# A change to a kernel

A Trainium2 kernel in raw Bass. Each change is traced through the code before it is run; then its result is given, and at the end why.

## The inputs

From the reference program:

~~~python
D_MODEL = 1024
BATCH = 1
SEQ = 512
DEPTH = 2
DEC_BATCH = 1
DEC_SEQ = 32
PAST_LEN = 1024
CHUNK = 64
N_MIXERS = 2
N_SB_LAYERS = (DEPTH + N_MIXERS - 1) // N_MIXERS
N_RW_LAYERS = DEPTH // N_MIXERS
SB_HEADS = 16
SB_HEAD_DIM = D_MODEL // SB_HEADS
Q_BLOCK = 128
RW_HEAD_DIM = 64
RW_HEADS = D_MODEL // RW_HEAD_DIM
RW_DECAY_LORA = max(32, int(round(1.8 * D_MODEL ** 0.5 / 32)) * 32)
RW_AAA_LORA = max(32, int(round(1.8 * D_MODEL ** 0.5 / 32)) * 32)
RW_MV_LORA = max(32, int(round(1.3 * D_MODEL ** 0.5 / 32)) * 32)
RW_GATE_LORA = max(32, int(round(0.6 * D_MODEL ** 0.8 / 32)) * 32)
RW_GN_EPS = 64e-5
N_MEM = 256
XA_HEADS = 4
XA_HEAD_DIM = D_MODEL // XA_HEADS
FFN_HIDDEN = ((8 * D_MODEL // 3 + 255) // 256) * 256
NORM_EPS = 1e-6
kernel_name = 'hybrid_stickbreak_rwkv7_stream'
~~~

The reference program's inputs, by name, type and shape:

~~~text
x_prompt: float32 [1, 512, 1024]
x_sample: float32 [1, 32, 1024]
mem_prompt: float32 [1, 256, 1024]
cache_sb_k: float32 [1, 1, 1024, 16, 64]
cache_sb_v: float32 [1, 1, 1024, 16, 64]
state_rwkv_wkv: float32 [1, 1, 16, 64, 64]
state_rwkv_shift: float32 [1, 1, 1024]
cache_mem_k: float32 [2, 1, 256, 4, 256]
cache_mem_v: float32 [2, 1, 256, 4, 256]
norm_mix: float32 [2, 1024]
norm_xattn: float32 [2, 1024]
norm_ffn: float32 [2, 1024]
norm_mem: float32 [2, 1024]
norm_final: float32 [1024]
sb_w_qkv: float32 [1, 1024, 3072]
sb_w_o: float32 [1, 1024, 1024]
rw_mu: float32 [1, 6, 1024]
rw_w_r: float32 [1, 1024, 1024]
rw_w_k: float32 [1, 1024, 1024]
rw_w_v: float32 [1, 1024, 1024]
rw_w_o: float32 [1, 1024, 1024]
rw_w0: float32 [1, 1024]
rw_w1: float32 [1, 1024, 64]
rw_w2: float32 [1, 64, 1024]
rw_a0: float32 [1, 1024]
rw_a1: float32 [1, 1024, 64]
rw_a2: float32 [1, 64, 1024]
rw_v0: float32 [0, 1024]
rw_v1: float32 [0, 1024, 32]
rw_v2: float32 [0, 32, 1024]
rw_g1: float32 [1, 1024, 160]
rw_g2: float32 [1, 160, 1024]
rw_k_k: float32 [1, 1024]
rw_k_a: float32 [1, 1024]
rw_r_k: float32 [1, 16, 64]
rw_lnx_w: float32 [1, 1024]
rw_lnx_b: float32 [1, 1024]
xa_w_q: float32 [2, 1024, 1024]
xa_w_kv: float32 [2, 1024, 2048]
xa_w_o: float32 [2, 1024, 1024]
ffn_w_gate_up: float32 [2, 1024, 5632]
ffn_w_down: float32 [2, 2816, 1024]
~~~

## The kernel

This version passes the check below. Parts that the changes do not touch are left out, as marked.

~~~python
from contextlib import ExitStack, contextmanager
import numpy as np
import concourse.bass as bass
from concourse import mybir
F32 = mybir.dt.float32
F32R = mybir.dt.float32r
I32 = mybir.dt.int32
BF16 = mybir.dt.bfloat16
ALU = mybir.AluOpType
ACT = mybir.ActivationFunctionType
AX_X = mybir.AxisListType.X
P = 128
D = 1024
KT = D // P
SEQ = 512
DEC = 32
T = SEQ + DEC
# ... lines 18 to 24 left out
FT = FF // P
DEPTH = 2
# ... lines 27 to 29 left out
REGION = KT * T
RING = 4
UNIT_KT = 8
# ... lines 33 to 37 left out
PRIMED = 1
# ... lines 39 to 54 left out
        self.base, self.splits, self.emptied = c.rounds, c.splits, list(c.emptied)
# ... lines 56 to 62 left out
def done(c, job, u, it=0):
    return c.unit_done[u % RING], it * job.rounds + (job.base + u // RING + 1)
def out_of(c, job, u, it=0):
# ... lines 66 to 73 left out
    def __init__(self, c, high, low, k=KT, t=T, high_at=0):
        self.high = c.region(high, k, t, high_at, F32R)
        self.full, self.low = c.region(low, k, t), c.region(low, k, t, dtype=F32R)
class Core:
    def __init__(self, nc, ctx, ins, outs):
# ... lines 79 to 83 left out
        self.high, self.high_r = self.aliased("weights_high", [P, 2, UNIT_KT, P])
# ... lines 85 to 92 left out
        self.slot_emptied = [nc.alloc_semaphore(f"slot_emptied{s}") for s in range(RING)]
# ... lines 94 to 96 left out
        self.emptied = [PRIMED] * RING
        self.jobs = []
# ... lines 99 to 122 left out
    def tile(self, name, shape, dtype=F32):
        return self.ctx.enter_context(self.nc.sbuf_tensor(name, shape, dtype))
# ... lines 125 to 128 left out
    def flat(self, r, n, at=0, dtype=F32):
        a = r * REGION + at
        if (a, n, dtype) not in self.views:
            name = f"words_{a}_{n}" + ("_r" if dtype == F32R else "")
            self.views[a, n, dtype] = self.nc.alloc_sbuf_tensor_at(name, [P, n], dtype, offset=self.base + 4 * a, align_bytes=4)
        return self.views[a, n, dtype][:]
def take_high(c, high, full):
    return c.nc.vector.tensor_scalar(high, full, 1.0, None, ALU.mult)
def take_low(c, low, full, high):
    return c.nc.vector.tensor_tensor(low, full, high.bitcast(F32), ALU.subtract)
# ... lines 139 to 155 left out
def multiply_unit(c, pe, job, it, u, x_ready=None, beside=None):
    nc, s, q = c.nc, u % RING, job.slot(u)
    w = job.tokens // 2 if job.tokens > 512 else job.tokens
    if job.parts:
        pe.wait_ge(c.weights_split[s], it * job.rounds + (job.splits + u // RING + 1))
    else:
        pe.wait_ge(c.weights_landed[s], it * (16 * job.rounds) + 16 * (job.base + u // RING + 1))
    if job.ready and u in job.ready:
        pe.wait_ge(*job.ready[u])
    if job.opens(u):
        pe.wait_ge(c.slot_emptied[q], it * len(job.closing(q)) + (job.emptied[q] + job.before(q, u)))
    if job.parts:
        high, low = c.high_r[:, s % 2], c.ring_r[:, s]
        x_high, x_low = job.parts(u)
        passes = [(high, x_high), (high, x_low), (low, x_high)]
    else:
        passes = [(c.ring[0:job.kp, s, :, 0:job.m(u)], job.moving(u))]
    n = job.kt(u)
    for k in range(n):
        if x_ready:
            pe.wait_ge(x_ready, k + 1)
        for h in range(job.tokens // w):
            for i, (weights, x) in enumerate(passes):
                last = nc.tensor.matmul(
                    c.psum[0:job.m(u), job.bank(q) + h, 0:w], weights[:, k, :], x[:, k, h * w:(h + 1) * w],
                    start=job.opens(u) and k == 0 and i == 0,
                    stop=job.closes(u) and k == n - 1 and i == len(passes) - 1)
        if beside:
            beside(k)
    last.then_inc(c.unit_done[s], 1)
def multiply_units(c, pe, job, norm=None):
# ... lines 187 to 191 left out
def split_unit(c, dve, job, it, u):
    s, n = u % RING, job.kt(u)
    full, low, high = c.ring[:, s, 0:n, :], c.ring_r[:, s, 0:n, :], c.high_r[:, s % 2, 0:n, :]
# ... lines 195 to 199 left out
    split = it * job.rounds + (job.splits + u // RING + 1)
# ... lines 201 to 228 left out
class Split:
    def __init__(self, c, name, full, high, low):
        self.c, self.full, self.high_part, self.low_part = c, full, high, low
        self.high, self.low = c.sem(name + "_high"), c.sem(name + "_low")
    def scalar(self, act):
        for k in range(KT):
            self.c.nc.scalar.activation(self.high_part[:, k, :], self.full[:, k, :], ACT.Copy).then_inc(self.high, 1)
    def vector(self, dve):
        for k in range(KT):
            dve.wait_ge(self.high, k + 1)
            take_low(self.c, self.low_part[:, k, :], self.full[:, k, :], self.high_part[:, k, :]).then_inc(self.low, 1)
# ... lines 240 to 248 left out
class Follow:
# ... lines 250 to 255 left out
        self.high, self.low = c.sem(name + "_high"), c.sem(name + "_low")
# ... lines 257 to 260 left out
        u, it = self.closing(k)
# ... lines 262 to 264 left out
    def scalar(self, act, k):
        nc = self.c.nc
        act.wait_ge(*out_of(self.c, self.job, *self.closing(k)))
        if self.high_part is not None:
            nc.scalar.activation(self.high_part[:, k, :], self.x[:, k, :], ACT.Identity, scale=self.gain[:, k:k + 1]).then_inc(self.high, 1)
        if k >= 3:
            act.wait_ge(self.totalled, k - 2)
        nc.scalar.activation(self.sq[k % 2] if k else self.total, self.x[:, k, :], ACT.Square).then_inc(self.squared, 1)
    def take_low(self, dve, k):
        dve.wait_ge(self.high, k + 1)
        self.c.nc.vector.scalar_tensor_tensor(out=self.low_part[:, k, :], in0=self.x[:, k, :], scalar=self.gain[:, k:k + 1],
                                              in1=self.high_part[:, k, :].bitcast(F32), op0=ALU.mult, op1=ALU.subtract).then_inc(self.low, 1)
# ... lines 277 to 282 left out
    def tensor(self, pe):
        c = self.c
        pe.wait_ge(self.totalled, KT - 1)
        for b in range(2):
            last = c.nc.tensor.matmul(c.psum[:, 6 + b, 0:HALF], c.ones[:], self.total[:, b * HALF:(b + 1) * HALF], start=True, stop=True)
        last.then_inc(self.summed, 1)
# ... lines 289 to 303 left out
        self.high, self.low = c.sem(name + "_high"), c.sem(name + "_low")
# ... lines 305 to 307 left out
    def scalar(self, act):
        nc = self.c.nc
        for k in range(KT + 1):
            if k < KT:
                if k >= 4:
                    act.wait_ge(self.summed, k - 3)
                nc.scalar.activation(self.sq[:, k % 4, :], self.x[:, k, :], ACT.Square).then_inc(self.squared, 1)
            if k >= 1:
                act.wait_ge(self.gained, k)
                nc.scalar.activation(self.parts.high[:, k - 1, :], self.parts.full[:, k - 1, :], ACT.Copy).then_inc(self.high, 1)
        act.wait_ge(self.meaned, 1)
        nc.scalar.activation(self.root, self.root, ACT.Sqrt).then_inc(self.rooted, 1)
    def tensor(self, pe):
        c = self.c
        for k in range(KT):
            pe.wait_ge(self.squared, k + 1)
            for b in range(self.nb):
                last = c.nc.tensor.matmul(c.psum[:, 6 + b, 0:self.w], c.ones[:], self.sq[:, k % 4, b * self.w:(b + 1) * self.w],
                                          start=k == 0, stop=k == KT - 1)
            last.then_inc(self.summed, 1)
    def vector(self, dve):
        for k in range(KT + 2):
            if k < KT:
                self.c.nc.vector.tensor_scalar(self.parts.full[:, k, :], self.x[:, k, :], self.gain[:, k:k + 1], None,
                                               ALU.mult).then_inc(self.gained, 1)
            j = k - 2
            if j >= 0:
                dve.wait_ge(self.high, j + 1)
                take_low(self.c, self.parts.low[:, j, :], self.parts.full[:, j, :], self.parts.high[:, j, :]).then_inc(self.low, 1)
# ... lines 337 to 345 left out
def project(c, job, nxt, by_vector, by_scalar, beside=None, norm=None, by_pool=None, starts=None):
# ... lines 347 to 394 left out
def scaled_to(c, dst, norm, scale=1.0):
# ... lines 396 to 496 left out
    for t, rows, base in ((stack[0], ROWS_A, 0), (stack[1], ROWS_B, P)):
        at = 0
# ... lines 499 to 506 left out
def turn_vectors(c, stack, landed):
    nc = c.nc
    turned, copied = c.sem("vectors_turned"), c.sem("vectors_copied")
# ... lines 510 to 525 left out
def load_turned(c, name, groups, landed=None):
# ... lines 527 to 529 left out
    turned, copied = c.sem(name + "_turned"), c.sem(name + "_copied")
# ... lines 531 to 566 left out
def project_qkv(c, job, nxt, norm, qkv, k_rows, v_rows, k_new, v_new, by_pool, past_loads, stored):
# ... lines 568 to 575 left out
    with c.stage() as block:
# ... lines 577 to 620 left out
        def _(act):
            norm.scalar(act)
            act.wait_ge(cleared, 1)
            for f in range(groups * tiles):
                g, i = divmod(f, tiles)
                cols = slice((g % 2) * 4 * P, (g % 2 + 1) * 4 * P)
                rows, new = (k_rows, k_new) if g < 2 else (v_rows, v_new)
# ... lines 628 to 641 left out
        self.k_landed, self.v_landed = ([c.nc.alloc_semaphore(f"past_{x}_landed{i}") for i in range(2)] for x in "kv")
# ... lines 643 to 648 left out
def stick_breaking(c, q, k, v_rows, v_new, past, o, spaces):
    nc = c.nc
    spaces = [list(w) for w in spaces]
# ... lines 652 to 683 left out
    o_done, o_copied, so_done, so_copied = c.sem("o_done"), c.sem("o_copied"), c.sem("sample_o_done"), c.sem("sample_o_copied")
    nc.scalar.preload_act_table_set("natural_log_exp_and_others")
    with c.stage() as block:
# ... lines 687 to 884 left out
        def _(act):
# ... lines 886 to 891 left out
            def high_part(u, p):
                act.wait_ge(sp_ready[u], p + 1)
                nc.scalar.activation(highs[u], sps[u], ACT.Copy).then_inc(sp_high[u], 1)
# ... lines 895 to 901 left out
            def copy_out(p):
                act.wait_ge(o_done, p + 1)
                nc.scalar.copy(o[:, p, 0:SEQ], c.psum[:, 7, :]).then_inc(o_copied, 1)
            for p in range(PAIRS):
# ... lines 906 to 919 left out
                nc.scalar.copy(past_kt[:, 512:PAST], c.psum[:, 7, :]).then_inc(past_kt_hi, 1)
# ... lines 921 to 932 left out
                nc.scalar.activation(r_high, sps["s"][:, 0:PAIR_WORDS], ACT.Copy).then_inc(sp_high["s"], 1)
            weights_s(PAIRS - 1)
            copy_out(PAIRS - 1)
class Memory:
    def __init__(self, c, name, source, gain, rows, junk, stats, high, low):
        self.c, self.source, self.gain, self.rows, self.junk = c, source, gain, rows, junk
        self.total, self.root, self.inv = (stats[:, 2 * i:2 * i + 2] for i in range(3))
        self.high_part, self.low_part = high, low
        self.landed, self.squared, self.rooted, self.inverted, self.scaled, self.turned, self.high, self.low = (
            c.sem(name + x) for x in ("_landed", "_squared", "_rooted", "_inverted", "_scaled", "_turned", "_high", "_low"))
    def load(self, act):
        act.dma_start(self.rows, self.source.rearrange("(m p) d -> p m d", p=P)).then_inc(self.landed, 16)
    def normalise(self, act):
        nc = self.c.nc
        act.wait_ge(self.landed, 16)
        for m in range(NMEM // P):
            if m:
                act.wait_ge(self.squared, m)
            nc.scalar.activation(self.junk, self.rows[:, m, :], ACT.Square, accum_out=self.total[:, m:m + 1]).then_inc(self.squared, 1)
        act.wait_ge(self.squared, NMEM // P)
        nc.scalar.activation(self.root, self.total, ACT.Ln, scale=1.0 / D, bias=self.c.eps[:, 0:1]).then_inc(self.rooted, 1)
# ... lines 954 to 956 left out
        for m in range(NMEM // P):
            nc.scalar.activation(self.rows[:, m, :], self.rows[:, m, :], ACT.Identity, scale=self.inv[:, m:m + 1]).then_inc(self.scaled, 1)
    def tile(self, k):
        return self.c.psum[:, 6 + k // 2 % 2, (k % 2) * NMEM:(k % 2 + 1) * NMEM]
    def turn(self, pe, g):
        c = self.c
        pe.wait_ge(self.scaled, NMEM // P)
# ... lines 964 to 968 left out
        last.then_inc(self.turned, 1)
    def take_high(self, act, g):
        act.wait_ge(self.turned, g + 1)
        for k in (2 * g, 2 * g + 1):
            self.c.nc.scalar.activation(self.high_part[:, k, :], self.tile(k), ACT.Identity, scale=self.gain[:, k:k + 1]).then_inc(self.high, 1)
    def take_low(self, dve, g):
        dve.wait_ge(self.high, 2 * g + 2)
        for k in (2 * g, 2 * g + 1):
            self.c.nc.vector.scalar_tensor_tensor(out=self.low_part[:, k, :], in0=self.tile(k), scalar=self.gain[:, k:k + 1],
                                                  in1=self.high_part[:, k, :].bitcast(F32), op0=ALU.mult, op1=ALU.subtract).then_inc(self.low, 1)
def mix_and_query(c, name, layer, o, kv, xq, nxt, mem, norm, kv_out, kv_rows, q_out, cached, s_kt, stored, split=None):
# ... lines 980 to 985 left out
    with c.stage() as block:
# ... lines 987 to 992 left out
        def _(pe):
            def turn_rows(i):
                pe.wait_ge(*out_of(c, kv, 4 * i + 3))
# ... lines 996 to 1033 left out
        def _(dve):
# ... lines 1035 to 1049 left out
            for u in range(xq.per):
                dve.wait_ge(*done(c, xq, u))
# ... lines 1052 to 1057 left out
                nc.vector.scalar_tensor_tensor(out=halves(q_out[:, u:u + 1, :]), in0=psum_of(c, xq, u), scalar=(D // XH) ** -0.5,
                                               in1=norm.inverse(), op0=ALU.mult, op1=ALU.mult).then_inc(c.slot_emptied[xq.slot(u)], 1)
            for u in range(kv.per - AHEAD):
                dve.wait_ge(*done(c, kv, u))
                split_unit(c, dve, kv, 0, u + AHEAD)
        @block.scalar
        def _(act):
            def copy_rows(i):
                for m in range(MT):
                    act.wait_ge(rows_turned, MT * i + m + 1)
                    nc.scalar.copy(kv_rows[:, m, 4 * i * P:4 * (i + 1) * P], c.psum[:, 6 + m, :]).then_inc(rows_copied, 1)
# ... lines 1069 to 1078 left out
            for s in range(RING):
                act.wait_ge(c.unit_done[s], xq.base)
            for src, rows in cached:
                act.dma_start(rows, src.rearrange("(m p) d -> p m d", p=P)).then_inc(cached_landed, 16)
            for g in range(4):
                act.wait_ge(cached_turned, g + 1)
                nc.scalar.copy(s_kt[:, 2 * g:2 * g + 2, :], c.psum[:, 6 + g % 2, :].rearrange("p (j n) -> p j n", j=2)).then_inc(cached_copied, 1)
            for u in range(kv.per):
                act.wait_ge(*done(c, kv, u))
                nc.scalar.copy(kv_out[:, u, :], psum_of(c, kv, u)).then_inc(c.slot_emptied[kv.slot(u)], 1)
                if u in (7, 11, 15):
                    copy_rows(u // 4 - 1)
            copy_rows(3)
            act.wait_ge(rows_copied, 4 * MT)
            for i, out in enumerate(("prompt_mem_k", "prompt_mem_v")):
                act.dma_start(c.outs[out][layer, 0].rearrange("(m p) h d -> p m (h d)", p=P), kv_rows[:, :, i * D:(i + 1) * D]).then_inc(stored, 16)
def cross_attention(c, name, q, kv, kv_rows, s_kt, s_v, o, scratch, rows_stored):
    nc = c.nc
    MT = NMEM // P
    QT = SEQ // P
    at = [0]
    def part(*shape):
        n = int(np.prod(shape))
        ap = c.flat(scratch, n, at=at[0])
        at[0] += n
        return ap if len(shape) == 1 else ap.rearrange("p (a b) -> p a b", a=shape[0])
    class Head:
        def __init__(self, g):
            self.q, self.v, self.s_v = part(2, T), part(MT, 2 * P), part(MT, 2 * P)
            self.prob, self.prob_s = part(QT, NMEM), part(NMEM)[0:DEC, :]
            self.prob_t, self.prob_ts = part(MT, SEQ), part(MT, DEC)
            self.neg_max, self.total, self.inverse = part(QT + 1), part(QT + 1), part(QT + 1)
            bank = [c.psum[:, 4 * g + b, :] for b in range(4)]
            self.z = c.psum[:, 4 * g:4 * g + 2, :].rearrange("p b (i n) -> p (b i) n", i=2)
            self.wide = bank[0:2]
            self.z_s = bank[2][0:DEC, 0:NMEM]
# ... lines 1115 to 1126 stand in the diff
        @block.sync
        def _(sp):
            sp.wait_ge(rows_stored, 32)
        @block.gpsimd
        def _(pool):
            with pool.Fori(0, XH // 2) as it:
                for g, hd in enumerate(heads):
                    pool.wait_ge(s("scored_s", g), it + PRIMED)
                    nc.gpsimd.tensor_copy(hd.q, q[:, bass.ds(it * 4 + 2 * g, 2), :]).then_inc(s("q_staged", g), 1)
                for g, hd in enumerate(heads):
                    pool.wait_ge(s("weighed", g), it * 2 + PRIMED)
                    nc.gpsimd.tensor_copy(hd.v, kv_rows[:, :, bass.ds(it * 4 * P + (D + 2 * g * P), 2 * P)]).then_inc(s("v_staged", g), 1)
                    pool.wait_ge(s("weighed_s", g), it + PRIMED)
                    nc.gpsimd.tensor_copy(hd.s_v, s_v[:, :, bass.ds(it * 4 * P + 2 * g * P, 2 * P)]).then_inc(s("s_v_staged", g), 1)
        @block.tensor
        def _(pe):
            with pe.Fori(0, XH // 2) as it:
                def keys(t, g, kk):
                    return t[:, bass.ds(it * 4 + (2 * g + kk), 1), :].rearrange("p o n -> p (o n)")
                for g, hd in enumerate(heads):
                    pe.wait_ge(s("q_staged", g), it + 1)
                    pe.wait_ge(s("o_copied", g), it * 2 + PRIMED)
# ... lines 1149 to 1156 left out
                for g, hd in enumerate(heads):
                    pe.wait_ge(s("o_s_copied", g), it + PRIMED)
                    pe.wait_ge(s("scaled", g), it * (QT + 1) + QT + 1)
                    for m in range(MT):
                        for i in range(QT):
                            last = nc.tensor.transpose(hd.wide[m][:, i * P:(i + 1) * P], hd.prob[:, i, m * P:(m + 1) * P], c.ident[:])
                        last.then_inc(s("turned", g), 1)
                    for m in range(MT):
                        last = nc.tensor.transpose(hd.turned_s[:, m * DEC:(m + 1) * DEC], hd.prob_s[:, m * P:(m + 1) * P], c.ident[0:DEC, 0:DEC])
                    last.then_inc(s("turned_s", g), 1)
                for g, hd in enumerate(heads):
                    pe.wait_ge(s("copied", g), it * 2 + 2)
                    pe.wait_ge(s("v_staged", g), it + 1)
                    for e in range(2):
# ... lines 1171 to 1173 left out
                        last.then_inc(s("weighed", g), 1)
                    pe.wait_ge(s("copied_s", g), it + 1)
# ... lines 1176 to 1180 left out
                    last.then_inc(s("weighed_s", g), 1)
        @block.vector
        def _(dve):
            with dve.Fori(0, XH // 2) as it:
                for g, hd in enumerate(heads):
                    dve.wait_ge(s("scored", g), it + 1)
                    nc.vector.tensor_reduce(hd.neg_max[:, 0:QT], hd.z, AX_X, ALU.max, negate=True).then_inc(s("maxed", g), 1)
                    dve.wait_ge(s("scored_s", g), it + 1 + PRIMED)
                    nc.vector.tensor_reduce(hd.neg_max[0:DEC, QT:QT + 1], hd.z_s, AX_X, ALU.max, negate=True).then_inc(s("maxed_s", g), 1)
                for g, hd in enumerate(heads):
                    dve.wait_ge(s("exped", g), it * QT + QT)
                    nc.vector.reciprocal(hd.inverse[:, 0:QT], hd.total[:, 0:QT]).then_inc(s("inverted", g), 1)
                    dve.wait_ge(s("exped_s", g), it + 1)
                    nc.vector.reciprocal(hd.inverse[0:DEC, QT:QT + 1], hd.total[0:DEC, QT:QT + 1]).then_inc(s("inverted", g), 1)
                    dve.wait_ge(s("inverted", g), it * 2 + 2)
                    for i in range(QT):
                        nc.vector.tensor_scalar(hd.prob[:, i, :], hd.prob[:, i, :], hd.inverse[:, i:i + 1], None, ALU.mult).then_inc(s("scaled", g), 1)
                    nc.vector.tensor_scalar(hd.prob_s, hd.prob_s, hd.inverse[0:DEC, QT:QT + 1], None, ALU.mult).then_inc(s("scaled", g), 1)
                for g, hd in enumerate(heads):
# ... lines 1200 to 1211 stand in the diff
                for g, hd in enumerate(heads):
                    act.wait_ge(s("maxed", g), it + 1)
                    for i in range(QT):
                        nc.scalar.activation(hd.prob[:, i, :], hd.z[:, i, :], ACT.Exp, bias=hd.neg_max[:, i:i + 1],
                                             accum_out=hd.total[:, i:i + 1]).then_inc(s("exped", g), 1)
                    act.wait_ge(s("maxed_s", g), it + 1)
                    nc.scalar.activation(hd.prob_s, hd.z_s, ACT.Exp, bias=hd.neg_max[0:DEC, QT:QT + 1],
                                         accum_out=hd.total[0:DEC, QT:QT + 1]).then_inc(s("exped_s", g), 1)
                for g, hd in enumerate(heads):
                    act.wait_ge(s("turned", g), it * 2 + 2)
                    nc.scalar.copy(hd.prob_t[:, 1, :], hd.wide[1]).then_inc(s("copied", g), 1)
# ... lines 1223 to 1231 stand in the diff
    silu_taken, multiplied, high, low, scaled = (c.sem(name + x) for x in (
        "_silu_taken", "_multiplied", "_hidden_high", "_hidden_low", "_scaled"))
    down.ready = {0: (low, 8), 1: (low, 15), 2: (low, FT)}
    def two(ap):
        return ap.rearrange("p (a b) -> p a b", a=2)
    def gate(it, i):
        nc.vector.wait_ge(*done(c, up, 2 * i, it))
        nc.vector.tensor_tensor(two(gated[:, i, :]), c.psum[:, 4 * i:4 * i + 2, 0:HALF], norm.inverse(),
                                ALU.mult).then_inc(c.slot_emptied[2 * i], 1)
    def multiply(it, i):
        full, tile_high, tile_low = (t[:, bass.ds(it * 2 + i, 1), :] for t in (hidden.full, hidden.high, hidden.low))
        nc.vector.wait_ge(*done(c, up, 2 * i + 1, it))
        nc.vector.tensor_tensor(halves(full), c.psum[:, 4 * i + 2:4 * i + 4, 0:HALF], norm.inverse(),
                                ALU.mult).then_inc(c.slot_emptied[2 * i + 1], 1)
        nc.vector.wait_ge(*out_of(c, up, 2 * i + 1, it))
        nc.vector.wait_ge(silu_taken, it * 2 + (i + 1))
        nc.vector.tensor_tensor(full, full, gated[:, i:i + 1, :], ALU.mult).then_inc(multiplied, 1)
        nc.vector.wait_ge(multiplied, it * 2 + (i + 1))
        take_high(c, tile_high, full).then_inc(high, 1)
        nc.vector.wait_ge(high, it * 2 + (i + 1))
        take_low(c, tile_low, full, tile_high).then_inc(low, 1)
    with c.stage() as block:
        @block.sync
        def _(sp):
            stream_weights(c, sp, o, up)
            stream_weights(c, sp, up, down)
# ... lines 1258 to 1272 stand in the diff
            with pe.Fori(0, down.iters) as it:
                for u in range(down.per):
                    multiply_unit(c, pe, down, it, u)
            tail.tensor(pe)
        @block.gpsimd
        def _(pool):
            norm.pool(pool)
# ... lines 1280 to 1286 stand in the diff
            norm.take_root(act)
            with act.Fori(0, up.iters) as it:
                for i in range(2):
                    act.wait_ge(*out_of(c, up, 2 * i, it))
                    nc.scalar.activation(gated[:, i, :], gated[:, i, :], ACT.Silu).then_inc(silu_taken, 1)
            nc.scalar.preload_act_table_set("natural_log_exp_and_others")
            for k in range(KT):
                tail.scalar(act, k)
            tail.take_root(act)
# ... lines 1296 to 1302 stand in the diff
                if u + AHEAD < o.per:
                    split_unit(c, dve, o, 0, u + AHEAD)
                else:
                    split_unit(c, dve, up, 0, u + AHEAD - o.per)
                if u >= 1:
                    norm.take_low(dve, u - 1)
            norm.take_low(dve, KT - 1)
            split_unit(c, dve, up, 0, 2)
            dve.wait_ge(norm.inverted, 1)
            gate(0, 0)
            split_unit(c, dve, up, 0, 3)
            multiply(0, 0)
            with dve.Fori(1, up.iters) as it:
                split_unit(c, dve, up, it, 0)
                gate(it - 1, 1)
                split_unit(c, dve, up, it, 1)
                multiply(it - 1, 1)
                split_unit(c, dve, up, it, 2)
                gate(it, 0)
                split_unit(c, dve, up, it, 3)
# ... lines 1323 to 1327 left out
            for n in range(down.n):
                if n % 3 == 2:
                    tail.add(dve, n // 3)
                else:
                    dve.wait_ge(*done(c, down, n % down.per, n // down.per))
                if n + AHEAD < down.n:
                    split_unit(c, dve, down, (n + AHEAD) // down.per, (n + AHEAD) % down.per)
            dve.wait_ge(tail.inverted, 1)
            for k in range(KT):
                nc.vector.scalar_tensor_tensor(out=out[:, k, :], in0=tail.x[:, k, :], scalar=tail.gain[:, k:k + 1], in1=tail.inv,
                                               op0=ALU.mult, op1=ALU.mult).then_inc(scaled, 1)
            dve.wait_ge(scaled, KT)
class Mix:
    def __init__(self, c, name, h, xx, m, parts):
        self.c, self.h, self.xx, self.m, self.parts = c, h, xx, m, parts
        self.mixed, self.high, self.low = c.sem(name + "_mixed"), c.sem(name + "_high"), c.sem(name + "_low")
    def mix(self, dve, k):
        at = self.m * KT + k
        self.c.nc.vector.scalar_tensor_tensor(out=self.parts.full[:, k, :], in0=self.xx[:, k, :], scalar=self.c.vec["rw_mu"][:, at:at + 1],
                                              in1=self.h[:, k, :], op0=ALU.mult, op1=ALU.add).then_inc(self.mixed, 1)
    def take_high(self, act, k):
        act.wait_ge(self.mixed, k + 1)
        self.c.nc.scalar.activation(self.parts.high[:, k, :], self.parts.full[:, k, :], ACT.Copy).then_inc(self.high, 1)
    def take_low(self, dve, k):
        dve.wait_ge(self.high, k + 1)
        take_low(self.c, self.parts.low[:, k, :], self.parts.full[:, k, :], self.parts.high[:, k, :]).then_inc(self.low, 1)
def time_mix(c, r, k, v, h, xx, mixed, parts, A, B, R, K, V, bonus, gate_low):
# ... lines 1355 to 1380 left out
    with c.stage() as block:
# ... lines 1382 to 1470 left out
        def _(dve):
            for n in range(KT):
                nc.vector.tensor_tensor(xx[:, n, 1:T], h[:, n, 0:T - 1], h[:, n, 1:T], ALU.subtract).then_inc(s["shifted"], 1)
            dve.wait_ge(s["shifted"], KT)
            nc.vector.tensor_scalar(xx[:, :, 0:1], h[:, :, 0:1], -1.0, None, ALU.mult).then_inc(s["shifted"], 1)
            nc.vector.tensor_tensor(xx[:, :, SEQ:SEQ + 1], c.vec["state_rwkv_shift"].rearrange("p (k o) -> p k o", o=1),
                                    h[:, :, SEQ:SEQ + 1], ALU.subtract).then_inc(s["shifted"], 1)
# ... lines 1478 to 1666 left out
        self.turned, self.x = take(L), take(L)
        self.w, self.u = take(L), take(L)
        self.state, self.faded = [take(L), take(L)], take(L)
def wkv(c, spaces, A, B, R, K, V, y, stored):
# ... lines 1671 to 1709 left out
    wide = c.flat(1, 6 * REGION).rearrange("p (r n) -> p r n", r=6)
# ... lines 1711 to 1717 left out
    with c.stage() as block:
# ... lines 1719 to 1833 left out
        def _(act):
            def rows(e, done, ready, n, src, dst):
# ... lines 1836 to 2009 left out
class GroupNorm:
# ... lines 2011 to 2014 left out
        self.high, self.low = c.sem("gn_high"), c.sem("gn_low")
# ... lines 2016 to 2067 left out
    def scale(self, dve, p):
        nc, c, y = self.c.nc, self.c, self.y[:, p:p + 1, :]
        dve.wait_ge(self.inverted, p + 1)
        nc.vector.tensor_tensor(halves(y), c.psum[:, 4:6, 0:HALF], self.inv[p % 2].rearrange("p (a b) -> p a b", a=2), ALU.mult).then_inc(self.scaled, 1)
        dve.wait_ge(self.scaled, p + 1)
        dve.wait_ge(self.biased, p + 1)
        nc.vector.scalar_tensor_tensor(out=self.y[:, p, :], in0=self.y[:, p, :], scalar=c.vec["rw_lnx_w"][:, p:p + 1], in1=self.bonus[:, p, :],
                                       op0=ALU.mult, op1=ALU.add).then_inc(self.weighed, 1)
        dve.wait_ge(self.weighed, p + 1)
        dve.wait_ge(self.gated, p + 1)
        nc.vector.tensor_tensor(halves(self.parts.full[:, p:p + 1, :]), self.gate, halves(y), ALU.mult).then_inc(self.full, 1)
    def take_low(self, dve, p):
        dve.wait_ge(self.high, p + 1)
        take_low(self.c, self.parts.low[:, p, :], self.parts.full[:, p, :], self.parts.high[:, p, :]).then_inc(self.low, 1)
def gate_and_query(c, name, layer, o, kv, xq, nxt, gn, mem, norm, kv_out, kv_rows, q_out, cached, s_kt, stored, states_stored):
# ... lines 2083 to 2088 left out
    with c.stage() as block:
# ... lines 2090 to 2099 left out
        def _(pe):
            def turn_rows(i):
                if i == 0:
                    pe.wait_ge(*out_of(c, kv, kv.per - 1))
# ... lines 2104 to 2140 left out
            pe.wait_ge(gn.full, PAIRS)
            pe.wait_ge(*out_of(c, kv, kv.per - 1))
# ... lines 2143 to 2157 left out
        def _(dve):
# ... lines 2159 to 2183 left out
            for u in range(xq.per):
                dve.wait_ge(*done(c, xq, u))
# ... lines 2186 to 2189 left out
                nc.vector.scalar_tensor_tensor(out=halves(q_out[:, u:u + 1, :]), in0=psum_of(c, xq, u), scalar=(D // XH) ** -0.5,
                                               in1=norm.inverse(), op0=ALU.mult, op1=ALU.mult).then_inc(c.slot_emptied[xq.slot(u)], 1)
        @block.scalar
        def _(act):
            def keep(j):
                act.wait_ge(*done(c, kv, j))
                nc.scalar.copy(kv_out[:, j, :], psum_of(c, kv, j)).then_inc(c.slot_emptied[kv.slot(j)], 1)
            def copy_rows(i):
                for m in range(MT):
                    act.wait_ge(rows_turned, MT * i + m + 1)
                    nc.scalar.copy(kv_rows[:, m, 4 * i * P:4 * (i + 1) * P], c.psum[:, 6 + m, :]).then_inc(rows_copied, 1)
# ... lines 2201 to 2228 left out
            for i, out in enumerate(("prompt_mem_k", "prompt_mem_v")):
                act.dma_start(c.outs[out][layer, 0].rearrange("(m p) h d -> p m (h d)", p=P), kv_rows[:, :, i * D:(i + 1) * D]).then_inc(stored, 16)
            norm.take_root(act)
            for s in range(RING):
                act.wait_ge(c.unit_done[s], xq.base)
            for src, rows in cached:
                act.dma_start(rows, src.rearrange("(m p) d -> p m d", p=P)).then_inc(cached_landed, 16)
            for g in range(4):
                act.wait_ge(cached_turned, g + 1)
                nc.scalar.copy(s_kt[:, 2 * g:2 * g + 2, :], c.psum[:, 6 + g % 2, :].rearrange("p (j n) -> p j n", j=2)).then_inc(cached_copied, 1)
def store_rows(c, name, x, stage, groups):
    nc = c.nc
    turned, copied, stored = c.sem(name + "_turned"), c.sem(name + "_copied"), c.sem(name + "_stored")
    steps = [(g, k) for g in range(len(groups)) for k in range(0, KT, 4)]
    with c.stage() as block:
        @block.tensor
        def _(pe):
            for i, (g, k) in enumerate(steps):
                t0, n, _ = groups[g]
                if i >= 4:
                    pe.wait_ge(copied, i - 3)
                for j in range(4):
                    last = nc.tensor.transpose(c.psum[0:n, i % 4, j * P:(j + 1) * P], x[:, k + j, t0:t0 + n], c.ident[:])
                last.then_inc(turned, 1)
        @block.vector
        def _(dve):
            for i, (g, k) in enumerate(steps):
                n = groups[g][1]
                dve.wait_ge(turned, i + 1)
                nc.vector.tensor_copy(stage[0:n, g, k * P:(k + 4) * P], c.psum[0:n, i % 4, :]).then_inc(copied, 1)
        @block.sync
        def _(sp):
            for g, (_, n, out) in enumerate(groups):
                sp.wait_ge(copied, 2 * g + 2)
                sp.dma_start(out, stage[0:n, g, :]).then_inc(stored, 16)
            sp.wait_ge(stored, 16 * len(groups))
def build(nc, ins, outs):
    with ExitStack() as ctx:
        c = Core(nc, ctx, ins, outs)
        x, h = c.region(0), c.region(1)
        h_parts, o_parts = Parts(c, 8, 1), Parts(c, 5, 1)
        xo_parts = Parts(c, 5, 2)
        xq_parts = [(c.region(2, dtype=F32R), c.region(r, dtype=F32R)) for r in (7, 5)]
        mem_parts = [[c.region(r, t=NMEM, at=i * KT * NMEM, dtype=F32R) for i in range(2)] for r in (8, 5)]
        ff_high, ff_low = c.region(8, dtype=F32R), c.region(1, dtype=F32R)
        qkv = c.region(2, k=3 * KT)
        xqs = [c.region(5), c.region(1)]
        hidden = Parts(c, 5, 2, k=FT)
        kvs = [c.region(r, k=2 * KT, t=NMEM) for r in (3, 7)]
        kv_rows = [c.region(r, k=2, t=2 * D) for r in (4, 8)]
        s_rows = [[c.region(r, k=2, t=D, at=i * 2 * D) for i in range(2)] for r in (1, 3)]
        scratch = [7, 4]
        mem_rows, s_kt = c.region(6, k=2, t=D), c.region(6, t=NMEM, at=2 * D)
        junk, mem_stats = c.flat(9, D, at=6 * T), c.flat(9, 6, at=6 * T + D)
        gated = c.region(9, k=2, at=6 * T)
        w_qkv = ins["sb_w_qkv"][0]
        def square_job(w, high, low):
            return Job(KT, KT, columns(w), parts=lambda u: (high, low), per=KT, slot=lambda u: u % 3)
        def kv_job(layer):
            return Job(2 * KT, KT, columns(ins["xa_w_kv"][layer]), parts=lambda u: mem_parts[layer], tokens=NMEM,
                       per=2 * KT, slot=lambda u: u % (3 - layer))
        def up_job(layer):
            w = ins["ffn_w_gate_up"][layer].rearrange("(k p) m -> p k m", p=P)
            return Job(2 * FT, KT, lambda it, u: w[:, :, bass.ds(it * (2 * P) + (u // 2) * P + (u % 2) * FF, P)],
                       parts=lambda u: (ff_high, ff_low))
        def down_job(layer):
            w = ins["ffn_w_down"][layer].rearrange("(k p) m -> p k m", p=P)
            cuts = [0, 8, 15, FT]
            def part(u):
                return tuple(t[:, cuts[u % 3]:cuts[u % 3 + 1], :] for t in (hidden.high, hidden.low))
            return Job(3 * KT, lambda u: cuts[u % 3 + 1] - cuts[u % 3],
                       lambda it, u: w[:, cuts[u % 3]:cuts[u % 3 + 1], bass.ds(it * (4 * P) + (u // 3) * P, P)],
                       parts=part, slot=lambda u: u // 3, opens=lambda u: u % 3 == 0,
                       closes=lambda u: u % 3 == 2, per=3 * RING)
        qkv_job = Job(3 * KT, KT, lambda it, u: w_qkv.rearrange("(k p) m -> p k m", p=P)[:, :, (u * P + D) % (3 * D):(u * P + D) % (3 * D) + P],
# ... lines 2304 to 2308 left out
        for layer in range(DEPTH):
            layer_jobs.append(dict(
                kv=kv_job(layer), xq=square_job(ins["xa_w_q"][layer], *xq_parts[layer]),
                xo=square_job(ins["xa_w_o"][layer], xo_parts.high, xo_parts.low), up=up_job(layer), down=down_job(layer)))
# ... lines 2313 to 2323 left out
        layer_jobs[1]["kv"].bank = lambda q: q
        states_stored = nc.alloc_semaphore("states_stored")
        mem_stored = [nc.alloc_semaphore(f"mem_rows_landed{layer}") for layer in range(DEPTH)]
# ... lines 2327 to 2330 left out
        def attend_memory(layer, o_job, split, nxt, gain, gn=None):
            jobs = layer_jobs[layer]
            n = f"xa{layer}"
            s_k, s_v = (ins[name][layer, 0].rearrange("m h d -> m (h d)") for name in ("cache_mem_k", "cache_mem_v"))
            mem = Memory(c, n + "_mem", ins["mem_prompt"][0], c.vec["norm_mem"][:, layer * KT:], mem_rows, junk, mem_stats, *mem_parts[layer])
            norm = Follow(c, n + "_norm", x, o_job, last_of, c.vec["norm_xattn"][:, layer * KT:], *xq_parts[layer])
            cached = [(s_k, s_rows[layer][0]), (s_v, s_rows[layer][1])]
            kv, rows, xq = kvs[layer], kv_rows[layer], xqs[layer]
            if gn:
                gate_and_query(c, n, layer, o_job, jobs["kv"], jobs["xq"], jobs["xo"], gn, mem, norm, kv, rows, xq, cached, s_kt,
                               mem_stored[layer], states_stored)
# ... lines 2342 to 2351 stand in the diff
        k_rows, v_rows = (c.region(r, k=KEY_TILES, t=D) for r in (6, 5))
        k_new, v_new = (c.flat(7, D, at=i * D) for i in range(2))
        past = Past(c, *([c.flat(r, PAST, at=at + i * PAST) for i in range(2)] for r, at in ((7, 2 * D), (6, 0))))
        rows_stored = nc.alloc_semaphore("qkv_rows_stored")
        project_qkv(c, qkv_job, sbo_job, norm, qkv, k_rows, v_rows, k_new, v_new, wkv_constants(c),
                    lambda sp: (past.load_k(sp, 0), past.load_k(sp, 1)), rows_stored)
        stick_breaking(c, qkv[:, 0:KT, :], qkv[:, KT:2 * KT, :], v_rows, v_new, past, h,
                       [(4, 0, REGION), (8, 0, 2 * REGION), (6, 2 * PAST, REGION - 2 * PAST)])
        A, B, r_out, k_out, v_out, sw = (c.flat(1, 6 * REGION)[:, i * REGION:(i + 1) * REGION].rearrange("p (k t) -> p k t", k=KT) for i in range(6))
        mixes = [Parts(c, 7, 6), Parts(c, 5, 8), Parts(c, 7, 6)]
        rkv = [square_job(ins[w][0], p.high, p.low) for w, p in zip(("rw_w_r", "rw_w_k", "rw_w_v"), mixes)]
        rkv[2].slot = lambda u: u % 2
        attend_memory(0, sbo_job, Split(c, "sb_o", o_parts.full, o_parts.high, o_parts.low), rkv[0], c.vec["norm_mix"][:, KT:])
        bonus = c.region(8)
        time_mix(c, *rkv, h, c.region(2), [c.region(3), c.region(4), c.region(5)], mixes, A, B, r_out, k_out, v_out, bonus, gate_low)
        spaces = [(c.flat(7, REGION), REGION, 0), (c.flat(6, REGION - DEC, at=DEC), REGION - DEC, 0), (c.ring_words(), RING * UNIT_KT * P, 0),
                  (c.flat(9, 6 * T, at=2 * T), 6 * T, 0), (c.high[:].rearrange("p s k n -> p (s k n)"), 2 * UNIT_KT * P, 0)]
        c.free_semaphores()
        wkv(c, spaces, A, B, r_out, k_out, v_out, A, states_stored)
        gn = GroupNorm(c, A, bonus, gate_low, c.region(2, k=2, t=D), out_parts)
        attend_memory(1, o_job, None, None, c.vec["norm_final"], gn)
        rows = outs["y_prompt"][0].rearrange("(g p) d -> g p d", p=P)
# ... lines 2374 to 2385 left out
def kernel(**inputs):
# ... lines 2387 to 2392 left out
    for name in _INS:
        a = _np.ascontiguousarray(inputs[name])
        arrays[f"in_{name}_dram"] = a
        ins[name] = nc.dram_tensor(f"in_{name}_dram", a.shape, _mybir.dt.from_np(a.dtype), kind="ExternalInput").ap()
    for name, shape in _OUTS:
        outs[name] = nc.dram_tensor(f"out_{name}_dram", shape, _mybir.dt.float32, kind="ExternalOutput").ap()
# ... lines 2399 to 2401 left out
~~~

## The check

Each version is built for the chip and then run in the instruction-level simulator with its race detector on. The run must end, and the outputs must be finite and agree with the reference within bounds. A version can fail by a data race, a semaphore race, a deadlock, NaN or inf, wrong values, a read of memory that it has not written, or a refusal by the build. The simulator fills memory that was never written with NaN and refuses most reads of bytes that still belong to an earlier tile.

## Change 1, to the kernel above

~~~diff
--- before.py
+++ after.py
@@ -1115,12 +1115,18 @@
             self.turned_s, self.o_s = bank[3][:, 0:MT * DEC], bank[3][:, MT * DEC:MT * DEC + 2 * DEC]
             self.sems = {}
             for x in ("q_staged", "v_staged", "s_v_staged", "scored", "maxed", "maxed_s", "exped", "exped_s", "inverted",
-                      "scaled", "turned", "copied", "turned_s", "copied_s"):
+                      "scaled", "turned", "copied", "turned_s", "copied_s", "o_taken", "o_s_taken"):
                 self.sems[x] = c.sem(f"{name}_{x}{g}")
             for x in ("scored_s", "weighed", "weighed_s", "o_copied", "o_s_copied"):
                 self.sems[x] = c.sem(f"{name}_{x}{g}", primed=True)
     heads = [Head(g) for g in range(2)]
     assert at[0] <= 3 * REGION
+    def tile(t, it, g, e):
+        return t[:, bass.ds(it * 4 + (2 * g + e), 1), 0:SEQ].rearrange("p o t -> p (o t)")
+    def tiles_s(t, it, g):
+        return t[:, bass.ds(it * 4 + 2 * g, 2), SEQ:T]
+    def out_s(hd):
+        return hd.o_s.rearrange("p (e t) -> p e t", e=2)
     def s(x, g):
         return heads[g].sems[x]
     with c.stage() as block:
@@ -1200,12 +1206,11 @@
                     dve.wait_ge(s("turned", g), it * 2 + 1)
                     nc.vector.tensor_copy(hd.prob_t[:, 0, :], hd.wide[0]).then_inc(s("copied", g), 1)
                 for g, hd in enumerate(heads):
-                    dve.wait_ge(s("weighed", g), it * 2 + 1 + PRIMED)
-                    nc.vector.tensor_scalar(o[:, bass.ds(it * 4 + 2 * g, 1), 0:SEQ].rearrange("p o t -> p (o t)"), hd.wide[0],
-                                            1.0, None, ALU.mult).then_inc(s("o_copied", g), 1)
-                    dve.wait_ge(s("weighed_s", g), it + 1 + PRIMED)
-                    nc.vector.tensor_scalar(o[:, bass.ds(it * 4 + 2 * g, 2), SEQ:T], hd.o_s.rearrange("p (e t) -> p e t", e=2),
-                                            1.0, None, ALU.mult).then_inc(s("o_s_copied", g), 1)
+                    for e in range(2):
+                        dve.wait_ge(s("o_taken", g), it * 2 + e + 1)
+                        take_low(c, tile(o.low, it, g, e), hd.wide[e], tile(o.high, it, g, e)).then_inc(s("o_copied", g), 1)
+                    dve.wait_ge(s("o_s_taken", g), it + 1)
+                    take_low(c, tiles_s(o.low, it, g), out_s(hd), tiles_s(o.high, it, g)).then_inc(s("o_s_copied", g), 1)
         @block.scalar
         def _(act):
             with act.Fori(0, XH // 2) as it:
@@ -1223,9 +1228,12 @@
                     act.wait_ge(s("turned_s", g), it + 1)
                     nc.scalar.copy(hd.prob_ts, hd.turned_s.rearrange("p (m t) -> p m t", m=MT)).then_inc(s("copied_s", g), 1)
                 for g, hd in enumerate(heads):
-                    act.wait_ge(s("weighed", g), it * 2 + 2 + PRIMED)
-                    nc.scalar.copy(o[:, bass.ds(it * 4 + (2 * g + 1), 1), 0:SEQ].rearrange("p o t -> p (o t)"), hd.wide[1]).then_inc(s("o_copied", g), 1)
-def feed_forward(c, name, o, up, down, nxt, split, norm, tail, hidden, gated, out):
+                    for e in range(2):
+                        act.wait_ge(s("weighed", g), it * 2 + e + 1 + PRIMED)
+                        nc.scalar.activation(tile(o.high, it, g, e), hd.wide[e], ACT.Copy).then_inc(s("o_taken", g), 1)
+                    act.wait_ge(s("weighed_s", g), it + 1 + PRIMED)
+                    nc.scalar.activation(tiles_s(o.high, it, g), out_s(hd), ACT.Copy).then_inc(s("o_s_taken", g), 1)
+def feed_forward(c, name, o, up, down, nxt, norm, tail, hidden, gated, out):
     nc = c.nc
     for job in (o, up, down):
         job.begin(c)
@@ -1258,15 +1266,16 @@
             stream_weights(c, sp, down, nxt)
         @block.tensor
         def _(pe):
+            def sum_norm(k):
+                if k == 1:
+                    pe.wait_ge(c.slot_emptied[3], up.emptied[3])
+                    norm.tensor(pe)
             for u in range(o.per):
-                multiply_unit(c, pe, o, 0, u, split.low if u == 0 else None)
-            multiply_unit(c, pe, up, 0, 0, norm.low)
-            pe.wait_ge(c.slot_emptied[3], up.emptied[3])
-            norm.tensor(pe)
-            for u in range(1, RING):
+                multiply_unit(c, pe, o, 0, u)
+            for u in range(RING):
                 if u == 3:
                     pe.wait_ge(norm.meaned, 1)
-                multiply_unit(c, pe, up, 0, u)
+                multiply_unit(c, pe, up, 0, u, norm.low if u == 0 else None, sum_norm if u == 1 else None)
             with pe.Fori(1, up.iters) as it:
                 for u in range(RING):
                     multiply_unit(c, pe, up, it, u)
@@ -1280,7 +1289,6 @@
             tail.pool(pool)
         @block.scalar
         def _(act):
-            split.scalar(act)
             for k in range(KT):
                 norm.scalar(act, k)
             nc.scalar.preload_act_table_set("natural_log_exp_and_others")
@@ -1296,7 +1304,6 @@
         @block.vector
         def _(dve):
             split_unit(c, dve, o, 0, 0)
-            split.vector(dve)
             split_unit(c, dve, o, 0, 1)
             for u in range(o.per):
                 norm.add(dve, u)
@@ -2342,10 +2349,10 @@
             else:
                 mix_and_query(c, n, layer, o_job, jobs["kv"], jobs["xq"], jobs["xo"], mem, norm, kv, rows, xq, cached, s_kt,
                               mem_stored[layer], split)
-            cross_attention(c, n, xq, kv, rows, s_kt, s_rows[layer][1], xo_parts.full, scratch[layer], mem_stored[layer])
+            cross_attention(c, n, xq, kv, rows, s_kt, s_rows[layer][1], xo_parts, scratch[layer], mem_stored[layer])
             norm = Follow(c, n + "_ffn_norm", x, jobs["xo"], last_of, c.vec["norm_ffn"][:, layer * KT:], ff_high, ff_low)
             tail = Follow(c, n + "_out_norm", x, jobs["down"], last_part, gain)
-            feed_forward(c, n, jobs["xo"], jobs["up"], jobs["down"], nxt, Split(c, n + "_o", xo_parts.full, xo_parts.high, xo_parts.low),
+            feed_forward(c, n, jobs["xo"], jobs["up"], jobs["down"], nxt,
                          norm, tail, hidden, gated, h)
         gate_low = c.flat(9, 2 * T).rearrange("p (k t) -> p k t", k=2)
         norm = Norm(c, "sb_norm", x, c.vec["norm_mix"], h_parts)
~~~

### Trace

1. The hunks in order.
   - Head semaphores: adds `o_taken` and `o_s_taken` per head, and the helpers `tile`, `tiles_s` and `out_s`.
   - Vector output: instead of two copies into `o`, it makes `take_low` into `o.low` for both halves and for the sample part. It reads `hd.wide[e]`, `hd.o_s` and `o.high`.
   - Scalar output: instead of one copy, it makes `ACT.Copy` into `o.high` for both halves and the sample part.
   - `feed_forward` signature: `split` is dropped.
   - Tensor queue: the `split.low` wait goes, and `norm.tensor` moves into `sum_norm`, called beside `up` unit 1.
   - Scalar and vector queues of `feed_forward`: `split.scalar` and `split.vector` go.
   - Call sites: `xo_parts` is passed where `xo_parts.full` was, and the `Split` argument goes.

2. Vector and scalar handshake within a head. For g, it=0: act waits `weighed` >= 0+0+1+1 = 2 for e=0, then 3 for e=1. Vector waits `o_taken` >= 1, then 2. At the last trip, it=1 (XH // 2 = 2), the waits are `weighed` 4 and 5 and `o_taken` 3 and 4. Each `o_taken` has one incrementing line, on one queue. `o_copied` still rises by 2 per trip, now all from Vector, and PE waits `it * 2 + PRIMED`. `o_s_copied` rises by 1 against `it + PRIMED`. Counts match.

3. Do ACT and DVE meet in a PSUM bank? Vector reads `hd.wide[e]` only after `o_taken`, which is attached to ACT's own read of that bank. While Vector reads bank 4g, ACT may read bank 4g+1, a different bank. `out_s` is in bank 4g+3, and Vector waits `o_s_taken`. PE reuse of these banks waits on Vector's `o_copied` and `o_s_copied`, which follow ACT's reads. This closes.

4. Operand legality. `take_low` gives `tensor_tensor` one PSUM input and one SBUF input; the Trainium skill's PSUM page allows at most one tensor from PSUM on VectorE. Shapes: `[P, SEQ]` on all three operands for `tile`, and `[P, 2, 32]` for `tiles_s` and `out_s`. `o.high` is F32R, bitcast to F32 inside `take_low`. These are fine.

5. Where do the new writes land? `xo_parts = Parts(c, 5, 2)`: high is region 5, low and full are region 2. Before, cross attention wrote its output to region 2 only. Region 5 is a new destination during this stage, so its other users are listed for both layers.

6. Layer 0: `xqs[0]` is `c.region(5)`, the query itself. Does writing `o.high` destroy queries still needed? Pool stages `q[:, bass.ds(it * 4 + 2 * g, 2), :]`, both tiles at full T, then raises `q_staged`; PE waits `q_staged` >= it+1 before scoring head g. ACT writes the same two tiles only after `weighed` and `weighed_s` of that trip, downstream of those scores. Later trips read other tiles. The in-place write is ordered. Scratch is region 7 onward, so it does not meet region 5 here.

7. Layer 1: q is region 1, kv region 7, rows region 8, s_v region 3, s_kt region 6 from word 2048. `scratch = [7, 4]` gives 4. How far does it reach? Words per head:
   - q 2*544 = 1088
   - v and s_v 512 each
   - prob 4*256 = 1024
   - prob_s 256
   - prob_t 2*512 = 1024
   - prob_ts 64
   - three statistics of 5, 15 together

   The sum is 4495, and two heads take 8990. REGION is 8*544 = 4352, so the scratch covers all of region 4, all of region 5 and 286 words of region 6. The assert `at[0] <= 3 * REGION` passes and does not test region 5 against `o`.

8. Overlap by words from the start of region 4. `o.high` tile 0 occupies 4352 to 4864 (its 512 prompt columns). Head 0's `prob_t` is 3392 to 4416, `prob_ts` 4416 to 4480, statistics to 4495. Head 1's `hd.q` is 4495 to 5583. Thus tile 0 covers the last 64 columns of head 0's `prob_t[:, 1, :]`, all of `prob_ts`, the statistics, and the start of head 1's q. Tile 1 starts at 4896 and its prompt part ends at 5408, inside head 1's q.

9. Does any wait order those accesses? Take Pool at it=1 in layer 1. It waits `scored_s` of g=1 >= 1 + PRIMED = 2, reached when trip 0's scores finish, and writes head 1's `hd.q` for trip 1. ACT at it=0, g=0 waits `weighed` >= 2 and writes tile 0 over the same words. Could Pool be held by something ACT finished? Pool's preceding instructions are trip 0's staging and the copy of head 0's q, which waits `scored_s` of g=0. Trip 0's v and s_v staging waited only for primed values. None of these follows ACT's output. In the other direction, ACT's trip-0 waits derive from trip-0 staging, not Pool's trip-1 copy. Two engines write the same bytes with nothing between them.

10. A second pair is PE against ACT. The weighing matmuls are partly left out, but `last.then_inc(s("weighed", g), 1)` stands inside `for e in range(2)`, after the wait on `copied`. ACT starts tile 0 at the first increment, overwriting part of `prob_t` and `prob_ts`. `weighed_s` is still to come for head 0 and follows a wait on `copied_s`, which guards `prob_ts`. If those matmuls read what their names say, that is another race. Step 9 does not need this.

11. Values: even on a favourable schedule, trip 1's q staging and probabilities for head 1 go over finished `o.high` tiles in region 5, so layer 1 would also be numerically wrong.

12. `feed_forward`. The removed `split.low` wait guarded parts now produced in an earlier stage. `sum_norm` runs at k == 1 of `up` unit 1, with the same wait on `slot_emptied[3]`; it writes banks 6 and 7 while unit 1 accumulates in banks 2 and 3 (`gate` and `multiply` show the layout). `norm.inverted` is awaited by Vector only after `split_unit(c, dve, up, 0, 2)`, and unit 1's split comes earlier in the loop. No cycle shows. All uses of `split` in the printed hunks are removed.

13. Weighing. Layer 0 and the feed-forward changes trace clean. In layer 1's cross attention, `o.high` shares region 5 with head scratch, and ACT's write has no order against Pool's next staging of head 1's q. The race is present on every schedule, whatever the timing, and precedes any output comparison. The forecast is a data race, with wrong values as the consequence behind it.

Verdict before the run: it fails with a data race (chance of passing: 3 in 100).

### Result

The version read memory that it had not written, or went out of bounds.

~~~text
RuntimeError: Attempt to read data for sbuf tensor words_20800_1024_18319 (id: 152) accessed memory that's potentially conflicting with
  - words_21760_4352_r_59 (line 133, 
~~~

## Trying a fix

Steps 7 and 8 found this. `words_20800_1024` is head 0's `prob_t`, region 4 plus 3392; `words_21760_4352_r` is `o.high`, region 5. The message is cut after the second name. Layer 1's scratch must leave region 5 and live operands alone, so it is split over dead words.

~~~diff
--- before.py
+++ after.py
@@ -1097,9 +1097,11 @@
     MT = NMEM // P
     QT = SEQ // P
-    at = [0]
+    spaces = [list(w) for w in scratch]
     def part(*shape):
         n = int(np.prod(shape))
-        ap = c.flat(scratch, n, at=at[0])
-        at[0] += n
+        space = next(w for w in spaces if w[2] >= n)
+        ap = c.flat(space[0], n, at=space[1])
+        space[1] += n
+        space[2] -= n
         return ap if len(shape) == 1 else ap.rearrange("p (a b) -> p a b", a=shape[0])
     class Head:
@@ -1121,5 +1123,4 @@
                 self.sems[x] = c.sem(f"{name}_{x}{g}", primed=True)
     heads = [Head(g) for g in range(2)]
-    assert at[0] <= 3 * REGION
     def tile(t, it, g, e):
         return t[:, bass.ds(it * 4 + (2 * g + e), 1), 0:SEQ].rearrange("p o t -> p (o t)")
@@ -2285,5 +2286,6 @@
         kv_rows = [c.region(r, k=2, t=2 * D) for r in (4, 8)]
         s_rows = [[c.region(r, k=2, t=D, at=i * 2 * D) for i in range(2)] for r in (1, 3)]
-        scratch = [7, 4]
+        scratch = [[(7, 0, 3 * REGION)],
+                   [(3, 4 * D, 2 * REGION - 4 * D), (3, 0, 2 * D), (6, 0, 2 * D), (7, 2 * D, REGION - 2 * D)]]
         mem_rows, s_kt = c.region(6, k=2, t=D), c.region(6, t=NMEM, at=2 * D)
         junk, mem_stats = c.flat(9, D, at=6 * T), c.flat(9, 6, at=6 * T + D)
~~~

Head 0's 4495 words fit the 4608 from region 3's tail through region 4. Head 1 uses the spent cached key rows, spent memory rows and, for `prob_t`, the value half of `kv`; `s_v`, `s_kt` and the keys stay clear. Region 5 then holds only `o.high`. Layer 0 keeps its addresses. The risk is a left-out reader of those spent words, or a later fault in the feed-forward stage; both look unlikely. Chance of passing: 84 in 100.

The patched version passed the check.

The run confirms that layer 1 passes once its scratch leaves region 5; it was not run on a chip. The patch cures the fault by placement: no wait is added and the change's `o.high` and `o.low` output stays. The assert on the total gives way to a room test per piece. Taking the words as spent rests partly on left-out lines. No piece was tested alone. The account of head 1 before the run is incomplete: its `prob_ts` and three statistics, 79 words in all, take the first space with room, which is the 113 words that head 0 leaves at the end of region 4.

## Why change 1 failed

The check's own rule decides: most reads of bytes that belong to another tile are refused, this one among them. Before the change, cross attention wrote its output only to `xo_parts.full` in region 2, so layer 1's scratch could run through region 5.

A chip would be harmed by the code alone: attention weights in head 0's `prob_t` can be overwritten before PE has read them, and trip 1's staging of head 1's q shares words with trip 0's output tiles, with no wait that orders the two. The weighing matmuls are partly left out, but the message names a read of `prob_t`.

The trace in hindsight. The overlap was found in steps 7 and 8, and step 10 described the reported tensors, yet set them aside: "Step 9 does not need this." Step 13 then took "The race is present on every schedule" as deciding, and compared it only with the output comparison. It never weighed the stated refusal to read bytes that still belong to an earlier tile, so its forecast named the wrong failure. ACT's write after `weighed` for e=0 can precede PE's e=1 read already in trip 0, while step 9's pair needs Pool's trip 1 staging.

Step 6 is partly false. ACT writes the prompt part of each tile after `weighed` alone and waits for `weighed_s` only before the sample part, as step 10 has it. The in-place write in layer 0 is still ordered, because `weighed` follows that head's scores.

The last sentence of step 12 is false: the last hunk still passes `split` in `mem_stored[layer], split)`. That is the parameter of `attend_memory`, handed to `mix_and_query`, and it does no harm.

Step 11 is partly false. Head 1's `prob` is at 6607 to 7631, but trip 0's four tiles end at 6528. Head 1's q, v and s_v staging of trip 1 shares words with those tiles, and the printed waits leave open which is written last; head 1's probabilities do not reach them. Head 0's `prob_t[:, 1, :]` and `prob_ts` of trip 1, which step 11 does not name, do overwrite finished words of tile 0, since ACT copies them after its own trip 0 output.

The unordered pair of step 9 follows from the printed waits, but no run shows it. The patched version lacks it, since no scratch piece lies in region 5.

To carry over. When a change moves an output to another region, add up the scratch pieces in words against it. If two named views overlap, check whether a read through one can follow a write through the other, and weigh the ownership check before forecasting a race.
